# A change to a kernel

A Trainium2 kernel in raw Bass. Each change is traced through the code before it is run; then its result is given, and at the end why.

## The inputs

From the reference program:

~~~python
D_MODEL = 1024
BATCH = 1
SEQ = 256
DEPTH = 2
GRID_W = 64
CTX_LEN = 256
N_MIXERS = 3
N_MOD = 9
D_FF = 2816
MACARON_W = 0.5
NORM_EPS = 1e-6
NEG_INF = -1e9
DA_HEADS = 8
DA_HEAD_DIM = 64
DA_Q_BLOCK = 128
ROPE_BASE = 10000.0
ROPE_PAIRS = DA_HEAD_DIM // 4
NA_HEADS = 16
NA_HEAD_DIM = D_MODEL // NA_HEADS
NA_ROWS = 8
NA_COLS = 16
RW_HEAD = 64
RW_HEADS = D_MODEL // RW_HEAD
RW_DECAY_LORA = 64
RW_AAA_LORA = 64
RW_GATE_LORA = 160
RW_LN_EPS = 64e-5
RMS_EPS = 1e-6
Q_BLOCK = 128
MLA_HEADS = 4
MLA_NOPE = 64
MLA_ROPE = 32
MLA_V = 64
MLA_Q_LORA = 256
MLA_KV_LORA = 128
MLA_WIDTH = MLA_HEADS * MLA_V
ROPE_THETA = 10000.0
GDN_HEADS = 4
GDN_DK = 128
GDN_DV = 128
GDN_CONV = 4
GDN_CHUNK = 64
GDN_WIDTH = GDN_HEADS * GDN_DV
MOBA_HEADS = 4
MOBA_DH = 64
MOBA_BLOCK = 256
MOBA_TOPK = 3
MOBA_WIDTH = MOBA_HEADS * MOBA_DH
T5_BUCKETS = 32
T5_MAX_DIST = 2048
MIX_WIDTH = MLA_WIDTH + GDN_WIDTH + MOBA_WIDTH
IN_COLS = sum(IN_SIZES)
_drawn_inputs = setup_inputs
def setup_inputs(seed=0):
    out = dict(first_inputs(seed))
    for name, value in second_inputs(seed + 1).items():
        if name != "x":
            out[name + "_2"] = value
    return out
def setup_inputs(seed=0):
    import zlib
    import numpy as np
    out = dict(_drawn_inputs(seed))
    spreads = {}
    factors = {'da_subln_g': 3.15,
     'na_rpb': 5.884,
     'norm_w_2': 6.126,
     'mla_q_norm_2': 8.0,
     'mla_kv_norm_2': 8.0,
     'gdn_norm_w_2': 8.0,
     't5_table_2': 3.663,
     'final_norm_w_2': 2.808}
    for name, (base, spread) in spreads.items():
        noise = np.random.default_rng([zlib.crc32(name.encode()), seed]).standard_normal(out[name].shape)
        drawn = base * np.exp(spread * noise) if base else spread * noise
        out[name] = __import__('jax').numpy.asarray(drawn.astype(out[name].dtype))
    for name, factor in factors.items():
        out[name] = (out[name] * factor).astype(out[name].dtype)
    return out
~~~

## The kernel

This version passes the check below. Parts that the changes do not touch are left out, as marked.

~~~python
from contextlib import ExitStack, contextmanager
import numpy as np
import concourse.bass as bass
from concourse import mybir
F32 = mybir.dt.float32
F32R = mybir.dt.float32r
ALU = mybir.AluOpType
ACT = mybir.ActivationFunctionType
AX = mybir.AxisListType
P = 128
D = 1024
DC = D // P
CTX, SEQ = 256, 256
T = CTX + SEQ
TT = T // P
LAYERS = 2
N_MOD = 9
F = 2816
FC = F // P
F0 = 12
SLOT = DC * 256
EPS = 1e-6
ADA_N = 512
ADA_HEAD = 5
GRID_W = 64
ROWS = SEQ // GRID_W
NA_ROWS, NA_COLS = 8, 16
NA_H = 16
RPB_R, RPB_C = 2 * NA_ROWS - 1, 2 * NA_COLS - 1
SPAN = (ROWS - 1) * RPB_C + GRID_W
LAM_INIT = 0.2
NEG = -1e30
IN2 = 3752
MLA_H, NOPE, ROPE, MLA_QK = 4, 64, 32, 96
GH = 4
GN = GH * (SEQ // P)
LEVELS = 7
CONV = 4
TAB = 384
PAD = CONV - 1
CONST_COLS = {}
# ... lines 42 to 104 left out
CONSTS = _constants()
class Tally:
    def __init__(self):
        self.n, self.term = 0, None
    def up(self, k=1):
        self.n += k
        return self.now()
    def now(self):
        return self.n if self.term is None else self.term + self.n
class Banks(Tally):
    def __init__(self, first, count):
        super().__init__()
        self.first, self.count, self.turn = first, count, None
    def take(self):
        bank = self.first + self.n % self.count
        free = self.n // self.count
        if self.turn is not None:
            free = self.turn + free
        return bank, self.up(), free
# ... lines 124 to 126 left out
        before = [t.n for t, _ in tallies]
# ... lines 128 to 139 left out
def build(nc, A, out, const, tab_dram, rows_dram):
    with ExitStack() as ctx:
        def sb(name, shape):
            return ctx.enter_context(nc.sbuf_tensor(name, shape, F32))
        def sem(name):
            return ctx.enter_context(nc.semaphore(name))
        banks = ctx.enter_context(nc.psum_tensor("banks", [P, 8, 512], F32))
        psum = [banks[:, b, :] for b in range(8)]
        hT = sb("hT", [P, DC, T])
        with nc.sbuf_tensor("scratch", [P, 2 * DC * T], F32) as scratch:
            pass
        uR = ctx.enter_context(nc.sbuf_tensor("uR", [P, 2, DC, T], F32R))
        with nc.sbuf_tensor("gR", [P, 2, F0, T], F32R) as gR:
# ... lines 153 to 156 left out
        wh = ctx.enter_context(nc.sbuf_tensor("wh", [P, 2, SLOT], F32R))
        wl = ctx.enter_context(nc.sbuf_tensor("wl", [P, 2, SLOT], F32R))
# ... lines 159 to 163 left out
        lams = sb("lams", [P, 8])
        warm = sb("warm", [P, 1])
        stat = sb("stat", [P, 2, 32])
        diag = sb("diag", [P, T])
        half = sb("half", [P, 2, T])
        with nc.sbuf_tensor("ada_buf", [P, 768 + DC * ADA_N], F32) as ada_buf:
# ... lines 170 to 195 left out
        HH = NA_H // 2
# ... lines 197 to 199 left out
        def c(name):
            a, b = CONST_COLS[name]
            return cst[:, a:b]
# ... lines 203 to 211 left out
        def piece(store, n):
            at[0] += n
            return store[:, at[0] - n:at[0]]
        def three(ap, m):
            return ap.rearrange("p (m n) -> p m n", m=m)
        convin = three(piece(big, 12 * (SEQ + 4)), 12)
# ... lines 218 to 237 left out
        XT = three(piece(big, GN * P), GN)
        Ym = three(piece(big, GN * P), GN)
        LT = three(piece(big, GN * P), GN)
# ... lines 241 to 245 left out
        EG = three(piece(yflat, GH * P), GH)
# ... lines 247 to 256 left out
        def v_norm(l, g):
            return vec[:, 0, (l * 6 + g) * DC:(l * 6 + g + 1) * DC]
        V_C, V_CC, V_NW = 96, 104, 112
        V_FIN, V_SUB, V_Q, V_KV, V_GN = 72, 80, 81, 85, 87
# ... lines 261 to 296 left out
        var_ready = sem("var_ready")
        root_ready = sem("root_ready")
# ... lines 299 to 325 left out
        block = ctx.enter_context(nc.Block())
        def da_items():
            for h in range(8):
                for t in range(TT):
                    nk = CTX if t < CTX // P else T
                    yield dict(
                        q=[bigc[64 * j:64 * j + 64, h, t * P:t * P + P] for j in range(2)],
                        k=[bigc[64 * j:64 * j + 64, 8 + h, 0:nk] for j in range(2)], nk=nk, scale=0.125,
                        v=[vtok[:, kt, h * P:h * P + P] for kt in range(nk // P)], rows=(0, P), cols=t * P)
        def na_items():
            for h in range(NA_H):
                r = 64 * (h % 2)
                for t in range(SEQ // P):
                    yield dict(
                        q=[bigc[r:r + 64, h // 2, CTX + t * P:CTX + t * P + P]], k=[bigc[r:r + 64, 8 + h // 2, :]],
                        nk=T, scale=1.0, na=(h, t),
                        v=[vtok[:, kt, h * 64:h * 64 + 64] for kt in range(TT)], rows=(r, r + 64), cols=t * P)
        def mla_items():
            for h in range(MLA_H):
                r = 64 * (h % 2)
                for t in range(2):
                    nk = (t + 1) * P
                    yield dict(q=[mq[0:MLA_QK, h, t * P:t * P + P]], k=[mk[0:MLA_QK, h, 0:nk]], nk=nk, scale=1.0,
                               bias=brev[:, 4, P * (1 - t):P * (1 - t) + nk],
                               v=[mv[:, kt, h * 64:h * 64 + 64] for kt in range(t + 1)], rows=(r, r + 64), cols=t * P)
        def moba_items():
            for h in range(4):
                r = 64 * (h % 2)
                for t in range(2):
                    nk = (t + 1) * P
                    yield dict(q=[mbq[r:r + 64, h // 2, t * P:t * P + P]], k=[mbk[r:r + 64, h // 2, 0:nk]], nk=nk,
                               scale=1.0, bias=brev[:, h, P * (1 - t):P * (1 - t) + nk],
                               v=[mbv[:, kt, h * 64:h * 64 + 64] for kt in range(t + 1)], rows=(r, r + 64),
                               cols=t * P)
        def item_base(counter, n):
            counter[0] += n
            return counter[0] - n
        HY = [(0, 256), (256, 160), (416, 256)] + [(672 + 256 * b, 256) for b in range(8)] + \
             [(2720, 8), (2728, 256), (2984, 256), (3240, 256), (3496, 256)]
        STAGES = ["ada", "ffn00", "da", "ffn01", "ffn10", "na", "ffn11", "hy0", "hy1"]
        run = STAGES
        ADA_STAGES = ("ffn00", "ffn01", "ffn10")
        ADA_TAIL = [24, 27, 30, 33]
        ADA_TAIL_FIRST = 16
        DA_STEPS = range(-8, 37)
        def da_unit(n):
            g, i = divmod(n + 8, 8)
            return (g, i) if g < 4 else (4, None)
        def da_head(n, after):
            h, r = divmod(n - 3 - after, 4)
            return h if r == 0 and 0 <= h < 8 else None
        def da_products():
            plan, taken, full = {}, 0, 0
            def take(key, counted=1):
                nonlocal taken, full
                full += counted
                plan[key] = (taken % 2, taken // 2, full)
                taken += 1
# ... lines 384 to 396 left out
        GA = da_products()
        def ada_parts(st):
            return (False, True) if st == "ffn10" else (st in ADA_STAGES,) * 2
        SIZES = []
        for st in run:
# ... lines 402 to 408 left out
        U_BEFORE_NA = 5 * 2 * DC
        U_BEFORE_HY1 = U_BEFORE_NA + 2 * DC + 4
        @block.sync
        def _(sp):
# ... lines 413 to 437 left out
            def small_tables():
                sp.wait_ge(line_ready, 1)
                sp.dma_start(tab_dram, tline).then_inc(line_out, 16)
                sp.wait_ge(line_out, 16)
            nblk = Tally()
            def block_in(s, pairs):
                b = nblk.now()
                if not isinstance(b, int) or b >= 2:
                    sp.wait_ge(w_lo, b - 1)
                nblk.up()
                for dst, src in pairs:
                    sp.dma_start(dst, src).then_inc(w_in[s], 16)
# ... lines 450 to 471 left out
            def cut(view, b, width, c0=0):
                if isinstance(b, int):
                    return view[:, :, c0 + b * width:c0 + (b + 1) * width]
                return view[:, :, bass.ds(b * width + c0, width)]
            def slot_of(s, kc, width):
                return wraw[:, s, 0:kc * width].rearrange("p (k n) -> p k n", k=kc)
            def columns(view, kc, width, c0=0):
                m = kc // 2
                return lambda s, b: [(slot_of(s, kc, width)[:, 0:m], cut(view, b, width, c0)[:, 0:m]),
                                     (slot_of(s, kc, width)[:, m:kc], cut(view, b, width, c0)[:, m:kc])]
# ... lines 482 to 487 left out
                        def gates(s, b, k0=k0):
                            slot = wraw[:, s, :].rearrange("p (k a n) -> p k a n", k=DC, a=2)
                            return [(slot[:, :, a], cut(w1, b, P, k0 * P + a * F)) for a in range(2)]
# ... lines 491 to 532 left out
            sp.wait_ge(out_done, 16)
        def rep(ap, m):
            return bass.AP(tensor=ap.tensor, offset=ap.offset, ap=[ap.ap[0], [0, m], ap.ap[1]])
        def wide(ap, m):
            return bass.AP(tensor=ap.tensor, offset=ap.offset, ap=[ap.ap[0], ap.ap[1], [0, m]])
        def shape_of(st):
            return (CTX, [1]) if st in ("ffn11", "na") else (0, [0, 1])
        SUB = {"ffn00": (0, 0), "da": (0, 1), "ffn01": (0, 2), "ffn10": (1, 0), "na": (1, 1), "ffn11": (1, 2)}
        ident, flip, ones, upto = c("ident"), c("flip"), c("ones"), c("upto")
        STEPS = MLA_QK ** -0.5
        SPREAD_AT = [2, 5, 8, 11]
        @block.tensor
        def _(pe):
# ... lines 546 to 549 left out
            def ada_mul(w, landed, value, o=psum[6]):
                n = tl["ada"].now()
                tl["ada"].up()
                pe.wait_ge(landed, value)
                if not isinstance(n, int) or n:
                    pe.wait_ge(ada_rows, n)
                for k in range(DC):
                    for j in range(4):
                        ins = mm(o[32 * j:32 * j + 32, 0:P], sc[:, k, :], w[:, k, j * P:j * P + P],
                                 start=(k == 0), stop=(k == DC - 1))
                ins.then_inc(ada_full, 1)
            def ada_turn(o=psum[7]):
                n = tl["adat"].now()
                tl["adat"].up()
                pe.wait_ge(ada_rows, n + 1)
                if not isinstance(n, int) or n:
                    pe.wait_ge(ada_added, n)
                nc.tensor.transpose(o[:, 0:P], adarow, ident).then_inc(ada_turned, 1)
            def ada_next(carries):
                if carries:
                    n = tl["ada"].now()
                    before = ADA_HEAD + (len(ADA_TAIL) if tl["ada"].n > ADA_TAIL_FIRST else 0)
                    ada_mul(adaw[ADA_HEAD - 1], ada_in[ADA_HEAD - 1], n * 16 + 16 * (2 - before))
            def bank(pool, frees):
                b, full, free = pool.take()
                if not (isinstance(free, int) and free == 0):
                    pe.wait_ge(frees[b - pool.first], free)
                return psum[b]
            def gbank():
                return bank(gemm, gemm_free)
            def sbank():
                return bank(small, small_free)
            def stats(groups, nt):
                o = sbank()
                for g, parts in enumerate(groups):
                    for t in range(nt):
                        for k, a in enumerate(parts):
                            ins = mm(o[:, g * nt + t:g * nt + t + 1], a[:, t * P:t * P + P], ones[:, 0:1],
                                     start=(k == 0), stop=(k == len(parts) - 1))
                ins.then_inc(small_full, 1)
            def spread(n):
                pe.wait_ge(diag_ready, tl["diag"].up())
                o = sbank()
                mm(o[:, 0:n], ones, diag[:, 0:n], start=True, stop=True).then_inc(small_full, 1)
            def prenorm(c0):
                o = sbank()
                for k in range(DC):
                    pe.wait_ge(sq_ready, tl["sq"].up())
                    ins = mm(o[:, 0:T - c0], ones, yT[:, k, c0:T], start=(k == 0), stop=(k == DC - 1))
                ins.then_inc(small_full, 1)
            def postnorm(c0):
                pe.wait_ge(sum_ready, tl["sum"].up())
                stats([[sqsum[:, c0:T]]], (T - c0) // P)
                spread(T - c0)
                tl["sq"].up(DC)
            def product3(o, parts):
                for n, (a, b, wait) in enumerate(parts):
                    if wait is not None:
                        pe.wait_ge(*wait)
                    mm(o, a[0], b[0], start=(n == 0), stop=False)
                    mm(o, a[0], b[1], start=False, stop=False)
                    ins = mm(o, a[1], b[0], start=False, stop=(n == len(parts) - 1))
                return ins
            def weights(s, kc, width):
                pe.wait_ge(w_lo, tl["w"].up())
                return [w[:, s, 0:kc * width].rearrange("p (k n) -> p k n", k=kc) for w in (wh, wl)]
            def both(pair, *at):
                return [x[(slice(None), *at)] for x in pair]
            u2 = (uR[:, 0], uR[:, 1])
            g2 = (gR[:, 0], gR[:, 1])
            def out_proj(src, c0, kc, width, blocks, ready, r0):
                with repeat(pe, blocks // 4, (gemm, 4 * width // P), (tl["w"], 4)) as i:
                    for b in range(4):
                        w = weights(b % 2, kc, width)
                        for j in range(width // P):
                            o = gbank()
                            first = b == 0 and j == 0
                            product3(o[:, 0:T - c0],
                                     [(both(w, k, slice(j * P, j * P + P)), both(src, k, slice(c0, T)),
                                       (ready, r0 + k + 1) if first else None)
                                      for k in range(kc)]).then_inc(gemm_full, 1)
# ... lines 631 to 646 left out
                def turn(i, it):
                    pe.wait_ge(probn_ready, tl["probn"].up())
                    o = sbank()
                    for kt in range(it["nk"] // P):
                        ins = nc.tensor.transpose(o[:, kt * P:kt * P + P], probn[:, i % 2, kt * P:kt * P + P], ident)
                    ins.then_inc(small_full, 1)
                def values(i, it):
                    if i % 4 == 0:
                        b, full, free = opsum.take()
                        obank[0] = psum[b]
                        if opsum.n > 2:
                            pe.wait_ge(o_taken, opsum.n - 2)
                    pe.wait_ge(probT_ready, tl["probT"].up())
                    r0, r1 = it["rows"]
                    for kt, v in enumerate(it["v"]):
                        ins = mm(obank[0][r0:r1, it["cols"]:it["cols"] + P], v, probT[:, i % 2, kt, :],
                                 start=(kt == 0), stop=(kt == len(it["v"]) - 1))
                    ins.then_inc(pv_done, 1)
# ... lines 665 to 681 left out
                def ga(*key):
                    slot, before, _ = GA[key]
                    if before:
                        pe.wait_ge(ga_free[slot], before)
                    return psum[slot]
# ... lines 687 to 759 left out
                def step_v(k=1):
                    pe.wait_ge(v_hyb, tl["vh"].up(k))
                def step_a(k=1):
                    pe.wait_ge(a_act, tl["aa"].up(k))
# ... lines 764 to 884 left out
                def tiles(f):
                    o = gbank()
                    for h in range(GH):
                        pairs = f(h)
                        for k, (a, b) in enumerate(pairs):
                            ins = mm(o[:, h * P:h * P + P], a, b, start=(k == 0), stop=(k == len(pairs) - 1))
                    ins.then_inc(gemm_full, 1)
# ... lines 892 to 939 left out
            for st in run:
# ... lines 941 to 967 left out
                elif st == "da":
# ... lines 969 to 973 left out
                    postnorm(c0)
                elif st == "na":
                    prenorm(0)
                    u0 = tl["u"].n
# ... lines 978 to 990 left out
                    with repeat(pe, 2, (gemm, 8), (tl["w"], 2)) as i:
                        for s in range(2):
                            w = weights(s, DC, 256)
                            for t in range(TT):
                                o = gbank()
                                product3(o[:, 0:256], [(both(u2, k, slice(t * P, t * P + P)), both(w, k), None)
# ... lines 997 to 1002 left out
                    postnorm(c0)
                elif st.startswith("hy"):
                    hybrid(int(st[2]))
            prenorm(CTX)
            pe.wait_ge(v_hyb, tl["vh"].up())
            for t in range(2):
                for g in range(2):
                    o = gbank()
                    for j in range(4):
                        ins = nc.tensor.transpose(o[:, j * P:j * P + P],
                                                  bigc[:, 4 * g + j, CTX + t * P:CTX + t * P + P], ident)
                    ins.then_inc(gemm_full, 1)
        @block.scalar
        def _(act):
            gemm, small = Banks(0, 4), Banks(4, 2)
            own = Tally()
            tl = {k: Tally() for k in ("h", "var", "n", "g", "gm", "sq", "negm", "probn", "pv", "o", "vh", "aa", "head",
                                       "yadd", "w0", "w1", "split", "ada")}
            def do(ins, *signals):
                ins.then_inc(act_step, 1)
                act.wait_ge(act_step, own.up())
                for s in signals:
                    act.sem_inc(s, 1)
            A_ = nc.scalar.activation
            def product(pool=None):
                pool = pool or gemm
                b, full, _ = pool.take()
                act.wait_ge(gemm_full if pool is gemm else small_full, full)
                return psum[b], (gemm_free if pool is gemm else small_free)[b - pool.first]
            def ada_load(carries, n, i):
                if carries:
                    l, c = divmod(n, N_MOD * D // ADA_N)
                    act.dma_start(adaw[ADA_HEAD - 1], ada_cols[l][:, :, bass.ds(i * ADA_N + c * ADA_N, ADA_N)]).then_inc(ada_in[ADA_HEAD - 1], 16)
            def ada_out(o=psum[6], *free):
                n = tl["ada"].now()
                tl["ada"].up()
                act.wait_ge(ada_full, n + 1)
                if not isinstance(n, int) or n:
                    act.wait_ge(ada_turned, n)
                do(A_(adarow, o[:, 0:P], ACT.Copy), ada_rows, *free)
            def warm_root():
                do(A_(warm[:, :], c("ones")[:, 0:1], ACT.Sqrt))
            def root(n):
                act.wait_ge(var_ready, tl["var"].up())
                do(A_(stat[:, 0, 0:n], stat[:, 0, 0:n], ACT.Sqrt), root_ready)
            def root_wide(streams):
                for s in streams:
                    act.wait_ge(var_ready, tl["var"].up())
                    r = rstd[:, s * CTX:s * CTX + SEQ]
                    do(A_(r, r, ACT.Sqrt), root_ready)
            def squares(c0):
                for k in range(DC):
                    act.wait_ge(h_ready, tl["h"].up())
                    A_(yT[:, k, c0:T], hT[:, k, c0:T], ACT.Square).then_inc(sq_ready, 1)
            def shift(l, sub, streams):
                for k in range(DC):
                    for s in streams:
                        act.wait_ge(n_ready, tl["n"].up())
                        a = slice(s * CTX, s * CTX + SEQ)
                        A_(uR[:, 0, k, a], yT[:, k, a], ACT.Identity,
                           bias=mod[:, l, 3 * sub * DC + k, s:s + 1]).then_inc(uh_ready, 1)
            def lead(s, n=SLOT):
                act.wait_ge(gemm_full, gemm.now())
                act.wait_ge(w_in[s], tl["w0" if s == 0 else "w1"].up(32))
                tl["split"].up()
                do(A_(wh[:, s, 0:n], wraw[:, s, 0:n], ACT.Copy), w_hi)
            def lead_next():
                b = tl["split"].n
                if b < len(SIZES):
                    lead(b % 2, SIZES[b])
            def split_heads(c0):
                for k in range(DC):
                    split_head(k, c0)
            def split_head(k, c0):
                act.wait_ge(head_ready, tl["head"].up())
                A_(uR[:, 0, k, c0:T], bigc[:, k, c0:T], ACT.Copy).then_inc(uh_ready, 1)
            def attention(items, spread_at=()):
                items = list(items)
                def exps(i, it):
                    act.wait_ge(negm_ready, tl["negm"].up())
                    if i >= 2:
                        act.wait_ge(probn_ready, tl["probn"].now() + i - 1)
                    for j in range(len(it["q"])):
                        o, free = product()
                        do(A_(prob[:, i % 2, j, 0:it["nk"]], o[:, 0:it["nk"]], ACT.Exp, bias=negm[:, i % 2, 1, j:j + 1],
                              scale=it["scale"], accum_out=rsum[:, i % 2, 0, j:j + 1]), free)
                    act.sem_inc(exp_ready, 1)
                def turned(i, it):
                    o, free = product(small)
                    if i >= 2:
                        act.wait_ge(pv_done, tl["pv"].now() + i - 1)
                    nk = it["nk"]
                    do(A_(probT[:, i % 2, 0:nk // P, :], o[:, 0:nk].rearrange("p (a n) -> p a n", n=P), ACT.Copy),
                       free, probT_ready)
# ... lines 1097 to 1108 left out
                def tail_load(p):
                    l, m = divmod(ADA_TAIL_FIRST + p, N_MOD * D // ADA_N)
                    act.dma_start(adaw[-1],
                                  ada_cols[l][:, :, m * ADA_N:(m + 1) * ADA_N]).then_inc(ada_in[-1], 16)
# ... lines 1113 to 1161 left out
                def step_v(k=1):
                    act.wait_ge(v_hyb, tl["vh"].up(k))
# ... lines 1164 to 1244 left out
                def keep(dst):
                    o, free = product()
                    do(A_(dst, o[:, :].rearrange("p (a n) -> p a n", n=P), ACT.Copy), free, a_act)
# ... lines 1248 to 1278 left out
            for st in run:
                c0, streams = shape_of(st)
                if st in SUB:
                    l, sub = SUB[st]
                    squares(0 if st == "na" else c0)
                    root_wide([0, 1] if st == "na" else streams)
                    small.up()
                    shift(l, sub, [0, 1] if st == "na" else streams)
                if st.startswith("ffn"):
                    w = T - c0
                    one = "p (a n) -> p a n"
                    for part, kc in enumerate((F0, FC - F0)):
                        carries = ada_parts(st)[part]
                        ada, n0 = [(tl["ada"], 1)] if carries else [], tl["ada"].n
                        with repeat(act, kc // 2, (gemm, 4), (own, 6 + len(ada)), (tl["g"], 2), (tl["gm"], 2), (tl["w0"], 32),
                                    (tl["w1"], 32), (tl["split"], 2), *ada) as i:
                            ada_load(carries, n0, i)
                            for s in range(2):
# ... lines 1297 to 1302 left out
                                act.wait_ge(gm_ready, tl["gm"].up())
                                do(A_(gR[:, 0, bass.ds(i * 2 + s, 1), c0:T], half[:, s:s + 1, 0:w], ACT.Copy), gh_ready)
                            if carries:
                                ada_out()
                        if part == 0:
                            with repeat(act, 2, (gemm, 4), (own, 8), (tl["w0"], 64), (tl["w1"], 64),
                                        (tl["split"], 4)) as i:
                                for b in range(4):
                                    o, free = product()
                                    do(A_(yT[:, bass.ds(i * 4 + b, 1), c0:T], o[:, 0:w].rearrange(one, a=1), ACT.Copy),
                                       free)
                                    lead(b % 2)
                    warm_root()
                    for k in range(DC):
# ... lines 1317 to 1319 left out
                        lead_next()
                    root((T - c0) // P)
                    small.up(2)
                elif st in ("da", "na"):
                    if st == "da":
                        da_heads()
                    for which, q0 in enumerate((c0, 0) if st == "na" else ()):
                        with repeat(act, 2, (gemm, 4), (own, 6), (tl["w0"], 32), (tl["w1"], 32), (tl["split"], 2)) as i:
                            for s in range(2):
                                for j in range(2):
                                    o, free = product()
                                    do(A_(bigc[:, bass.ds(i * 4 + (8 * which + 2 * s + j), 1), q0:T],
                                          o[:, 0:T - q0].rearrange("p (a n) -> p a n", a=1), ACT.Copy,
                                          scale=0.125 if st == "na" and which == 0 else 1.0), free, qkv_ready)
                                lead(s)
                    if st == "na":
                        with repeat(act, 2, (gemm, 8), (own, 2), (tl["w0"], 32), (tl["w1"], 32), (tl["split"], 2)) as i:
                            for s in range(2):
                                gemm.up(4)
                                lead(s)
                        attention(na_items())
                        warm_root()
                        split_heads(c0)
                    for k in range(DC):
                        o, free = product()
                        do(A_(yT[:, k, c0:T], o[:, 0:T - c0], ACT.Copy))
                        do(A_(bigc[:, DC + k, c0:T], o[:, 0:T - c0], ACT.Square), free, sq_ready)
                        if k % 2 == 1:
                            lead_next()
                    root((T - c0) // P)
                    small.up(2)
                elif st.startswith("hy"):
                    hybrid(int(st[2]))
            squares(CTX)
            root_wide([1])
            small.up()
            for t in range(2):
                for g in range(2):
                    o, free = product()
                    do(A_(stage[:, t, g * 512:(g + 1) * 512], o[:, :], ACT.Copy), free)
            act.sem_inc(out_ready, 1)
        @block.vector
        def _(dve):
            gemm, small = Banks(0, 4), Banks(4, 2)
            own = Tally()
            tl = {k: Tally() for k in ("root", "silu", "exp", "pv", "aa", "sq", "split", "uh", "gh", "ada")}
            V = nc.vector
            def do(ins, *signals):
                ins.then_inc(vec_step, 1)
                dve.wait_ge(vec_step, own.up())
                for s in signals:
                    dve.sem_inc(s, 1)
            def product(pool=None):
                pool = pool or gemm
                b, full, _ = pool.take()
                dve.wait_ge(gemm_full if pool is gemm else small_full, full)
                return psum[b], (gemm_free if pool is gemm else small_free)[b - pool.first]
            def ada_add(o=psum[7], *free):
                n = tl["ada"].now()
                tl["ada"].up()
                dve.wait_ge(ada_turned, n + 1)
                m = mods[:, 4 * n:4 * n + 4, :] if isinstance(n, int) else mods[:, bass.ds(n * 4, 4), :]
                do(V.tensor_tensor(m, m, o[:, 0:P].rearrange("p (a n) -> p a n", n=32)[:, :, 0:2], ALU.add),
                   ada_added, *free)
            def coef_in(l, sub):
                m = mod[:, l]
                do(stt(coefA[:, 3 * l + sub], m[:, (3 * sub + 1) * DC:(3 * sub + 2) * DC, :], 1.0,
                       wide(v_norm(l, 2 * sub), 2), ALU.add, ALU.mult))
            def coef_out(l, sub):
                m = mod[:, l]
                do(stt(coefG[:, 3 * l + sub], m[:, (3 * sub + 2) * DC:(3 * sub + 3) * DC, :], 1.0 if sub == 1 else 0.5,
                       wide(v_norm(l, 2 * sub + 1), 2)))
            def norm_stats(n, means):
                o, free = product(small)
                for a, b, inv, eps in means:
                    do(V.tensor_scalar(stat[:, 0, a:b], o[:, a:b], inv, eps, ALU.mult, ALU.add))
                dve.sem_inc(free, 1)
                dve.sem_inc(var_ready, 1)
                dve.wait_ge(root_ready, tl["root"].up())
                do(V.reciprocal(stat[:, 1, 0:n], stat[:, 0, 0:n]))
            def diagonal(a, nt):
                do(V.tensor_tensor(diag[:, 0:nt * P].rearrange("p (a n) -> p a n", n=P), rep(ident, nt),
                                   wide(stat[:, 1, a:a + nt], P), ALU.mult), diag_ready)
            def spread(a, nt):
                diagonal(a, nt)
                return product(small)
            def spreads(firsts, nt, use):
                for n, a in enumerate(firsts):
                    if n == 0:
                        diagonal(a, nt)
                    r, free = product(small)
                    if n + 1 < len(firsts):
                        diagonal(firsts[n + 1], nt)
                    use(n, r, free)
            def stt(out_, in0, scalar, in1, op0=ALU.mult, op1=ALU.mult):
                return V.scalar_tensor_tensor(out=out_, in0=in0, scalar=scalar, in1=in1, op0=op0, op1=op1)
            def stream_norm(c0, streams):
                o, free = product(small)
                for s in streams:
                    a = s * CTX
                    do(V.tensor_scalar(rstd[:, a:a + SEQ], o[:, a - c0:a - c0 + SEQ], 1.0 / D, EPS, ALU.mult, ALU.add),
                       var_ready)
                dve.sem_inc(free, 1)
                for s in streams:
                    dve.wait_ge(root_ready, tl["root"].up())
                    r = rstd[:, s * CTX:s * CTX + SEQ]
                    do(V.reciprocal(r, r))
            def prenorm(i6, c0, streams):
                stream_norm(c0, streams)
                l, sub = i6 // 3, i6 % 3
                parts = [(k, s) for k in range(DC) for s in streams]
                for n in range(len(parts) + 2):
                    if n < len(parts):
# ... lines 1433 to 1441 left out
            def rest(s, n=SLOT):
                dve.wait_ge(w_hi, tl["split"].up())
                do(V.tensor_tensor(wl[:, s, 0:n], wraw[:, s, 0:n], wh[:, s, 0:n].bitcast(F32), ALU.subtract), w_lo)
            def rest_next():
                b = tl["split"].n
                if b < len(SIZES):
                    rest(b % 2, SIZES[b])
            def residual(i6, c0, streams, chunks, squares):
                for k in range(DC):
                    chunks(k)
# ... lines 1452 to 1465 left out
                for k in range(DC + 1):
                    if k < DC:
                        for s in streams:
                            a = slice(s * CTX, s * CTX + SEQ)
                            stt(yT[:, k, a], yT[:, k, a], coefG[:, i6, k, s:s + 1],
                                r[:, s * CTX - c0:s * CTX - c0 + SEQ]).then_inc(vec_step, 1)
                            scaled.append(own.up())
                    if k:
                        dve.wait_ge(vec_step, scaled[k * len(streams) - 1])
                        V.tensor_tensor(hT[:, k - 1, c0:T], hT[:, k - 1, c0:T], yT[:, k - 1, c0:T],
                                        ALU.add).then_inc(h_ready, 1)
                dve.sem_inc(free, 1)
            def split_heads(k, c0):
                dve.wait_ge(uh_ready, tl["uh"].up())
                V.tensor_tensor(uR[:, 1, k, c0:T], bigc[:, k, c0:T], uR[:, 0, k, c0:T].bitcast(F32),
                                ALU.subtract).then_inc(on_ready, 1)
            def attention(items, take, spread_at=(), use=None):
                items = list(items)
                def turns(i):
                    return small.n + i + sum(j < i for j in spread_at)
                def table(i, it):
                    h, t = it["na"]
                    if i >= 2:
                        dve.wait_ge(gemm_full, gemm.n)
                    m = maskb[:, t, :].rearrange("p (r n) -> p r n", r=ROWS)
                    raw = rawb[t][h // HH][:, h % HH, 0:1]
                    raw = bass.AP(tensor=raw.tensor, offset=raw.offset, ap=[raw.ap[0], [RPB_C, ROWS], [1, GRID_W]])
                    do(V.tensor_tensor(m, raw, rep(c("win"), ROWS), ALU.mult))
                    do(V.tensor_tensor(m, m, rep(c("notwin"), ROWS), ALU.add), bias_ready)
                def peak(i, it):
                    for j in range(len(it["q"])):
                        o, _ = product()
                        do(V.reduce_max(negm[:, i % 2, 0, j:j + 1], o[:, 0:it["nk"]], AX.X))
                    n = len(it["q"])
                    do(V.tensor_scalar(negm[:, i % 2, 1, 0:n], negm[:, i % 2, 0, 0:n], -it["scale"], None, ALU.mult),
                       negm_ready)
                def normalise(i, it):
                    n, nk, b = len(it["q"]), it["nk"], i % 2
                    dve.wait_ge(exp_ready, tl["exp"].up())
                    do(V.reciprocal(rsum[:, b, 1, 0:n], rsum[:, b, 0, 0:n]))
                    if i >= 2:
                        dve.wait_ge(small_full, turns(i - 2) + 1)
                    if n == 2:
                        do(V.tensor_scalar(lams[:, 5:6], rsum[:, b, 1, 1:2], lams[:, 4:5], None, ALU.mult))
                        do(V.tensor_scalar(prob[:, b, 1, 0:nk], prob[:, b, 1, 0:nk], lams[:, 5:6], None, ALU.mult))
                        do(stt(probn[:, b, 0:nk], prob[:, b, 0, 0:nk], rsum[:, b, 1, 0:1], prob[:, b, 1, 0:nk],
                               ALU.mult, ALU.add), probn_ready)
# ... lines 1513 to 1515 left out
                def output(i):
                    if i % 4 == 3:
                        dve.wait_ge(pv_done, tl["pv"].now() + i + 1)
                        take(i // 4, psum[6 + obank[0] % 2])
                        obank[0] += 1
                if "na" in items[0]:
                    table(0, items[0])
                    table(1, items[1])
                peak(0, items[0])
                for i, it in enumerate(items):
                    if i + 2 < len(items) and "na" in it:
                        table(i + 2, items[i + 2])
                    if i + 1 < len(items):
# ... lines 1529 to 1542 left out
            def da_heads():
                items = list(da_items())
                exp0, pv0 = tl["exp"].n, tl["pv"].n
                for n in DA_STEPS:
# ... lines 1547 to 1552 left out
                    if 0 <= n < len(items):
                        b, nk = n % 2, items[n]["nk"]
                        dve.wait_ge(exp_ready, exp0 + n + 1)
                        do(V.reciprocal(rsum[:, b, 1, 1:2], rsum[:, b, 0, 1:2]))
                        do(stt(lams[:, 5:6], rsum[:, b, 1, 1:2], lams[:, 4:5], sums1[:, n:n + 1]))
                        if n >= 2:
                            dve.wait_ge(tr_full, n - 1)
                        do(stt(probn[:, b, 0:nk], prob[:, b, 1, 0:nk], lams[:, 5:6], prob[:, b, 0, 0:nk], ALU.mult, ALU.add),
                           probn_ready)
                    h = da_head(n, 5)
                    if h is not None:
                        slot, _, full = GA["spread", h]
                        dve.wait_ge(ga_full, full)
                        do(stt(bigc[:, h, :], bigc[:, h, :], lams[:, 6:7], psum[slot]), ga_free[slot], head_ready)
                    h = da_head(n, 2)
                    if h is not None:
                        dve.wait_ge(pv_done, pv0 + 4 * h + 4)
                        do(V.tensor_copy(bigc[:, h, :], psum[7]), o_taken, o_ready)
                    h = da_head(n, 4)
                    if h is not None:
                        dve.wait_ge(root_ready, tl["root"].up())
                        do(V.reciprocal(stat[:, 1, 0:TT], stat[:, 0, 0:TT]))
                        diagonal(0, TT)
                    if i is not None:
                        if 2 <= i < 6:
                            slot, _, full = GA["rot", n]
                            x = bigc[:, 8 * (i // 4) + 2 * g + i % 2, CTX:T]
                            dve.wait_ge(ga_full, full)
                            do(V.tensor_tensor(half[:, 0, 0:SEQ], psum[slot][:, 0:SEQ], c("sin"), ALU.mult), ga_free[slot])
                            do(V.tensor_tensor(x, x, c("cos"), ALU.mult))
                            do(V.tensor_tensor(x, x, half[:, 0, 0:SEQ], ALU.add), rope_ready)
                        if i >= 4:
                            slot, _, full = GA["unit", n]
                            dve.wait_ge(ga_full, full)
                            do(V.tensor_copy(vtok[:, i - 4, g * 256:g * 256 + 256], psum[slot][:, 0:256]), ga_free[slot], v_ready)
                        if i in (1, 3, 7):
                            rest_next()
                    h = da_head(n, 3)
                    if h is not None:
                        slot, _, full = GA["stats", h]
                        es = sums1[:, h * TT:(h + 1) * TT]
                        do(stt(es, es, EPS, es))
                        dve.wait_ge(ga_full, full)
                        do(stt(stat[:, 0, 0:TT], psum[slot][:, 0:TT], 1.0 / P, es, ALU.mult, ALU.add), ga_free[slot], var_ready)
                    for h in range(8):
                        if n == max(24 + h, 4 * h + 8):
# ... lines 1599 to 1606 left out
            def hybrid(l):
                def step_a(k=1):
                    dve.wait_ge(a_act, tl["aa"].up(k))
# ... lines 1610 to 1621 left out
                def convolve(k):
                    for j in range(CONV):
                        w = vec[:, 3, (l * CONV + j) * 12 + k:(l * CONV + j) * 12 + k + 1]
                        x = convin[:, k, j:j + SEQ]
                        if j == 0:
                            do(V.tensor_scalar(cvo[:, k, :], x, w, None, ALU.mult))
                        else:
                            do(stt(cvo[:, k, :], x, w, cvo[:, k, :], ALU.mult, ALU.add))
                for n in range(len(HY)):
                    if 3 <= n <= 8:
                        o, free = product()
                        do(V.tensor_copy(convin[:, 2 * (n - 3):2 * (n - 3) + 2, PAD:PAD + SEQ],
                                         o[:, :].rearrange("p (a n) -> p a n", a=2)), free)
                    elif n == 11:
                        o, free = product()
                        do(V.tensor_copy(gs[:, 0:2, :], o[:, 0:16].rearrange("p (a n) -> p a n", a=2)), free)
                    elif n == 14:
                        o, free = product()
                        do(V.tensor_copy(mbv, o[:, :].rearrange("p (a n) -> p a n", a=2)), free)
# ... lines 1641 to 1646 left out
                def g2(j):
                    return gs[:, j, :].rearrange("p (a n) -> p a n", a=2)
                do(V.tensor_tensor(g2(3), ab, rep(galog[:, l, 1, :], 2), ALU.add))
                do(V.tensor_scalar(gs[:, 4, :], gs[:, 3, :], -1.0, None, ALU.mult))
                do(V.tensor_scalar(gs[:, 5, :], gs[:, 3, :], 0.0, None, ALU.max))
# ... lines 1652 to 1686 left out
                def take(k, o):
                    gate = (mgate if k < 2 else cgate)[:, k % 2, :]
                    do(V.tensor_tensor(yc[:, (0, 1, 6, 7)[k], :], o[:, 0:SEQ], gate, ALU.mult), o_taken)
                def scale_qk(p, r, free):
                    x = cvo[:, 2 * p:2 * p + 2, :]
                    do(stt(x, x, P ** -0.5 if p < 2 else 1.0, r[:, :].rearrange("p (a n) -> p a n", a=2)), free, v_hyb)
# ... lines 1693 to 1711 left out
                for t in range(2):
                    o, free = product()
                    x = LT[:, 4 * t:4 * t + 4, :]
                    do(V.tensor_tensor(x, o[:, :].rearrange("p (a n) -> p a n", n=P), DTm[:, 4 * t:4 * t + 4, :],
                                       ALU.mult), free)
                    do(V.tensor_tensor(x, x, rep(c("strict"), 4), ALU.mult))
                dve.sem_inc(v_hyb, 1)
                for t in range(2):
# ... lines 1720 to 1726 left out
                dve.sem_inc(v_hyb, 1)
                do(V.tensor_tensor(Xm, Ym, rep(c("low0"), GN), ALU.mult))
                do(stt(Xm, Xm, -1.0, rep(ident, GN), ALU.mult, ALU.add))
                gemm.up(2)
                step_a(2)
                def level(m):
                    a = CONST_COLS["lowT"][0] + m * P
                    return rep(cst[:, a:a + P], GN)
                do(V.tensor_tensor(XT, LT, level(0), ALU.mult))
                do(stt(XT, XT, -1.0, rep(ident, GN), ALU.mult, ALU.add))
                do(V.tensor_tensor(LmT, LT, level(1), ALU.mult), v_hyb)
                for m in range(1, LEVELS):
# ... lines 1739 to 1758 left out
                step_a(2)
                norm_stats(8, [(0, 8, 1.0 / P, EPS)])
                def rest_of(k):
                    dve.wait_ge(uh_ready, tl["uh"].up())
                    V.tensor_tensor(uR[:, 1, k:k + 2, CTX:T], yc[:, k:k + 2, :],
                                    uR[:, 0, k:k + 2, CTX:T].bitcast(F32), ALU.subtract).then_inc(u_ready, 1)
                def scale_out(p, r, free):
                    x = oraw[:, 2 * p:2 * p + 2, :]
                    do(stt(x, x, vec[:, 1, V_GN + l:V_GN + l + 1], r[:, :].rearrange("p (a n) -> p a n", a=2)), free)
                    do(V.tensor_tensor(yc[:, 2 + 2 * p:4 + 2 * p, :], x, gz[:, 2 * p:2 * p + 2, :], ALU.mult), v_hyb)
                spreads([0, 4], 4, scale_out)
                for k in (0, 6, 2, 4):
                    rest_of(k)
                for b in range(4):
                    o, free = product()
                    x = hT[:, 2 * b:2 * b + 2, CTX:T]
                    do(V.tensor_tensor(x, x, o[:, :].rearrange("p (a n) -> p a n", a=2), ALU.add), free, h_ready,
                       h_ready)
                    rest_next()
            dve.sem_inc(g_ready, 2)
            do(V.memset(ada_buf[:, 0:DC * 32], 0.0))
            do(V.memset(t5w[0:32, 4:5], 0.0))
            do(V.memset(t5w[32:33, :], 1.0), t5_set)
            o, free = product(small)
            for j, r in enumerate((128, 89, 72, 96)):
                do(V.tensor_copy(vec[:, j, 0:r], o[:, j * P:j * P + r]))
            dve.sem_inc(free, 1)
            dve.sem_inc(vec_ready, 1)
            for l in range(LAYERS):
                do(V.tensor_copy(mod[:, l], wide(vec[:, 1 + l, 0:N_MOD * DC], 2)))
            for k in range(DC):
                o, free = product()
                do(V.tensor_copy(hT[:, k, :], o[:, :]), free, h_ready)
            o, free = product(small)
            do(V.tensor_copy(tline, o[0:5, 0:TAB]), free, line_ready)
            dve.wait_ge(lam_in, 16)
            for j in range(2):
                do(V.tensor_tensor_reduce(half[:, 0, 0:64], lamv[:, 128 * j:128 * j + 64],
                                          lamv[:, 128 * j + 64:128 * j + 128], 1.0, 0.0, ALU.mult, ALU.add,
                                          lams[:, j:j + 1]))
            dve.sem_inc(lam_exp, 1)
            dve.wait_ge(lam_exp, 2)
            do(V.tensor_tensor(lams[:, 4:5], lams[:, 3:4], lams[:, 2:3], ALU.subtract))
            do(V.tensor_scalar(lams[:, 4:5], lams[:, 4:5], -LAM_INIT, None, ALU.add))
            do(V.tensor_scalar(lams[:, 6:7], vec[:, 1, V_SUB:V_SUB + 1], 1.0 - LAM_INIT, None, ALU.mult))
            for n in range(ADA_HEAD - 1):
                ada_add()
            coef_in(0, 0)
            for b in range(2):
                rest_next()
            for st in run:
                c0, streams = shape_of(st)
                if st in SUB:
                    l, sub = SUB[st]
                    both = st == "na"
                    prenorm(3 * l + sub, 0 if both else c0, [0, 1] if both else streams)
                    tl["sq"].up(DC)
                if st.startswith("ffn"):
                    w = T - c0
                    for part, kc in enumerate((F0, FC - F0)):
                        ada = [(tl["ada"], 1)] if ada_parts(st)[part] else []
                        with repeat(dve, kc // 2, (gemm, 4), (own, 6 + len(ada)), (tl["silu"], 2), (tl["gh"], 2),
                                    (tl["split"], 2), *ada) as i:
                            for s in range(2):
# ... lines 1823 to 1830 left out
                                dve.wait_ge(gh_ready, tl["gh"].up())
                                k = bass.ds(i * 2 + s, 1)
                                do(V.tensor_tensor(gR[:, 1, k, c0:T], half[:, s:s + 1, 0:w],
                                                   gR[:, 0, k, c0:T].bitcast(F32), ALU.subtract), g_ready)
# ... lines 1835 to 1839 left out
                    if st == "ffn00":
                        coef_out(0, 0)
                        coef_in(0, 1)
                        coef_out(0, 1)
                    elif st == "ffn01":
                        for sb_ in range(2):
                            coef_in(1, sb_)
                        coef_out(1, 0)
                    elif st == "ffn10":
                        ada_add()
                        coef_out(1, 1)
                        coef_in(1, 2)
                        coef_out(1, 2)
                    def add(k):
                        o, free = product()
                        do(V.tensor_tensor(yT[:, k, c0:T], yT[:, k, c0:T], o[:, 0:w], ALU.add), free, y_added)
                    residual(3 * l + sub, c0, streams, add, sqT)
                elif st in ("da", "na"):
                    if st == "da":
# ... lines 1859 to 1874 left out
                        def take(k, o):
                            do(V.tensor_copy(bigc[:, k, CTX:T], o[:, 0:SEQ]), o_taken, head_ready)
# ... lines 1877 to 1886 left out
INS = ["x", "c", "ctx", "c_ctx", "ada_w", "ada_b", "norm_g", "ffn_w_in", "ffn_w_out", "da_w_in", "da_w_out",
# ... lines 1888 to 1890 left out
def kernel(**inputs):
# ... lines 1892 to 1895 left out
    for name in INS:
        a = np.ascontiguousarray(inputs[name])
        arrays[f"in_{name}"] = a
        A[name] = nc.dram_tensor(f"in_{name}", a.shape, F32, kind="ExternalInput").ap()
    arrays["in_constants"] = CONSTS
    const = nc.dram_tensor("in_constants", CONSTS.shape, F32, kind="ExternalInput").ap()
    tab = nc.dram_tensor("distance_lines", (5, TAB), F32).ap()
    out = nc.dram_tensor("out_rows", (1, SEQ, D), F32, kind="ExternalOutput").ap()
    rows = nc.dram_tensor("adaln_rows", (LAYERS, 2, N_MOD * D), F32).ap()
# ... lines 1905 to 1908 left out
~~~

## The check

Each version is built for the chip and then run in the instruction-level simulator with its race detector on. The run must end, and the outputs must be finite and agree with the reference within bounds. A version can fail by a data race, a semaphore race, a deadlock, NaN or inf, wrong values, a read of memory that it has not written, or a refusal by the build. The simulator fills memory that was never written with NaN and refuses most reads of bytes that still belong to an earlier tile.

## Change 1, to the kernel above

~~~diff
--- before.py
+++ after.py
@@ -1044,7 +1044,6 @@
                 do(A_(warm[:, :], c("ones")[:, 0:1], ACT.Sqrt))
             def root(n):
                 act.wait_ge(var_ready, tl["var"].up())
-                do(A_(stat[:, 0, 0:n], stat[:, 0, 0:n], ACT.Sqrt), root_ready)
             def root_wide(streams):
                 for s in streams:
                     act.wait_ge(var_ready, tl["var"].up())
@@ -1358,6 +1357,23 @@
                     o, free = product()
                     do(A_(stage[:, t, g * 512:(g + 1) * 512], o[:, :], ACT.Copy), free)
             act.sem_inc(out_ready, 1)
+        @block.gpsimd
+        def _(pool):
+            def root(n):
+                pool.wait_ge(var_ready, var.up())
+                nc.gpsimd.tensor_tensor(stat[:, 1, 0:n], stat[:, 0, 0:n], rep(lams[:, 7:8], n)[:, :, 0], ALU.pow).then_inc(root_ready, 1)
+            var = Tally()
+            for st in run:
+                c0, streams = shape_of(st)
+                if st in SUB:
+                    var.up(len([0, 1] if st == "na" else streams))
+                    if st == "da":
+                        for h in range(8):
+                            root(TT)
+                    root((T - c0) // P)
+                elif st.startswith("hy"):
+                    var.up()
+                    root(4); root(16); root(8)
         @block.vector
         def _(dve):
             gemm, small = Banks(0, 4), Banks(4, 2)
@@ -1396,7 +1412,6 @@
                 dve.sem_inc(free, 1)
                 dve.sem_inc(var_ready, 1)
                 dve.wait_ge(root_ready, tl["root"].up())
-                do(V.reciprocal(stat[:, 1, 0:n], stat[:, 0, 0:n]))
             def diagonal(a, nt):
                 do(V.tensor_tensor(diag[:, 0:nt * P].rearrange("p (a n) -> p a n", n=P), rep(ident, nt),
                                    wide(stat[:, 1, a:a + nt], P), ALU.mult), diag_ready)
@@ -1571,7 +1586,6 @@
                     h = da_head(n, 4)
                     if h is not None:
                         dve.wait_ge(root_ready, tl["root"].up())
-                        do(V.reciprocal(stat[:, 1, 0:TT], stat[:, 0, 0:TT]))
                         diagonal(0, TT)
                     if i is not None:
                         if 2 <= i < 6:
@@ -1777,6 +1791,7 @@
                     rest_next()
             dve.sem_inc(g_ready, 2)
             do(V.memset(ada_buf[:, 0:DC * 32], 0.0))
+            do(V.memset(lams[:, 7:8], -0.5))
             do(V.memset(t5w[0:32, 4:5], 0.0))
             do(V.memset(t5w[32:33, :], 1.0), t5_set)
             o, free = product(small)
~~~

### Trace

1. Hunks, in order.
 - ACT `root(n)`: the Sqrt on `stat[:, 0, 0:n]` goes, and with it one `act_step` increment and the ACT `root_ready` increment. The `var_ready` wait stays.
 - New `@block.gpsimd`: its own tally `var`; reads `stat[:, 0, 0:n]` and `lams[:, 7:8]` broadcast n times, writes `stat[:, 1, 0:n]`, increments `root_ready`.
 - DVE `norm_stats`: the reciprocal into `stat[:, 1]` goes; the `root_ready` wait stays.
 - DVE `da_heads`: the same removal for `TT` columns.
 - DVE opening: a memset of `lams[:, 7:8]` to -0.5.
 No PSUM bank and no new space is touched.

2. Arithmetic. Before: sqrt in place in row 0, then reciprocal into row 1. After: row 0 to the power -0.5 into row 1. The consumer is `wide(stat[:, 1, a:a + nt], P)` in `diagonal`, which reads row 1 only. No printed line reads the square root in row 0 afterwards. The inputs are a sum or a mean of squares plus eps, or `psum[slot] * 1/P + es` with `es` = EPS times a squared sum, so the base is positive. The value is the same up to rounding.

3. Operands. Is the exponent operand well formed? `rep` gives `[ap[0], [0, n], ap[1]]`, here [P, n, 1]; `[:, :, 0]` leaves [P, n] with step 0. The output and first input are [P, n] with step 1. `lams` has 8 columns, so column 7 is inside. All three operands are F32 in SBUF starting at partition 0. GPSIMD may not touch PSUM, and none is here. The Trainium skill names a GPSIMD `tensor_tensor` as an ordinary elementwise instruction; it does not say whether `pow` is among its ALU operations. That stays a small open risk for the build.

4. Who writes column 7? `do(V.memset(lams[:, 7:8], -0.5))` runs near the start of the DVE stream and `do` waits on `vec_step`. Other printed uses of `lams` on DVE are `j:j+1` for j = 0, 1, then 3, 2, 4, 5 and 6. The ACT side of `lam_exp` is left out. The first `var_ready` increment comes in the first `prenorm`, later on the same DVE stream, after the memset's completed wait. Pool reads only behind that increment, so the bytes are written and ordered.

5. Pool's `var_ready` counts, by hand. DVE's `stream_norm` signals once per stream. `ffn00`: streams [0, 1], so `var.up(2)` reaches 2; then `root(4)` waits for 3. `da`: up 2 gives 5; eight `root(4)` wait for 6 to 13; the last `root(4)` waits for 14. `ffn01` gives 16, then 17; `ffn10` gives 19, then 20. `na`: the code takes 2 streams, giving 22, then `root(2)` waits for 23, because `T - c0` = 256. DVE's `na` calls `prenorm` with `[0, 1]`, which agrees. `ffn11`: one stream, 24, then `root(2)` waits for 25. Each `hy`: up 1, then 4, 16 and 8 columns. The printed `norm_stats(8, ...)` matches the last; the calls for 4 and 16 are in the left-out part of `hybrid`. The final `root_wide([1])` belongs to ACT alone.

6. Does ACT's own count survive? `root` still does `tl["var"].up()`, so later `root_wide` waits keep their targets. The dropped `do` removes both the increment and the `own.up()`, so `act_step` targets stay aligned. DVE's removed and added `do` calls balance in the same way. These calls stand outside the printed `repeat` loops, so the constants such as `(own, 6 + len(ada))` are unaffected.

7. `root_ready` now has two producers, ACT's `root_wide` and Pool's `root`. Can DVE's wait be met by the wrong one? DVE waits for every `stream_norm` root before going on. For value 3: Pool acts only after `var_ready` reaches 3, which DVE signals after having waited for `root_ready` 2. Going back, `root_wide` of the next stage needs `var_ready` 4, signalled after DVE waited for `root_ready` 3. In `da_heads`, the `da_head(n, 4)` block waits at step 7 + 4h, while `da_head(n, 3)` signals at step 6 + 4h; the next signal is at 10 + 4h. One Pool root is outstanding at a time. The increments of the two engines are thus chained through DVE, and no wait is ambiguous.

8. Data order on `stat`. Read after write: row 0 is written under `do`, whose wait finishes before `var_ready` is incremented. Row 1 is written by the instruction that carries `.then_inc(root_ready, 1)`, a completion signal, which DVE waits on before `diagonal`. Write after read: `diagonal` is itself waited for by `do`; the next row 0 write and the next `var_ready` follow it on DVE. In `spreads` all diagonals are issued before the next `norm_stats`. Consecutive Pool instructions are no barrier between Q7 cores by the skill's GPSIMD page, but each Pool root is separated by a DVE wait on the previous one's completion.

9. Removed ordering: DVE's wait on `root_ready` used to imply that ACT had finished all its compute before its root. Does any DVE access depend on that? In `residual`, DVE scales `yT` in place after ACT has copied or squared it. ACT signals `sq_ready` after the copy and square in `da`/`na`, DVE keeps a `sq` tally, and PE's `postnorm` waits on `sum_ready` before stats; the DVE lines that consume `sq_ready` are left out. In `da_heads`, the scaling of `bigc[:, h, :]` stands behind `ga_full` of the spread, and the statistics before it come from PE. In `hybrid`, `step_a(2)` precedes `norm_stats(8, ...)`, covering `oraw`; the other sites are partly left out. No printed access is left unordered.

10. Deadlock? Pool waits only on DVE, DVE waits on Pool after signalling, and ACT's leftover waits are met by the same signals. The names `rep`, `shape_of`, `SUB`, `run` and `lams` exist in `build`; `var` is assigned before the first call of `root`. No other printed gpsimd block exists.

11. Weighing. No certain fault follows from the printed lines. The riskiest new access is Pool's write of `stat[:, 1, 0:n]` against DVE's `diagonal`; it is closed by `.then_inc(root_ready, 1)` with `dve.wait_ge(root_ready, tl["root"].up())`. The remaining risks are the legality of `pow` on this engine and an ACT-to-DVE ordering hidden in the left-out parts. The forecast is a pass.

Verdict before the run: it passes the check (chance of passing: 76 in 100).

### Result

The version passed the check.

## Why change 1 passed

A near version produced NaN or inf:

~~~text
NonfiniteError: banks has 9 nonfinite elements, 0.01373291015625%
~~~

From that version to this one:

~~~diff
--- before.py
+++ after.py
@@ -1362,5 +1362,5 @@
             def root(n):
                 pool.wait_ge(var_ready, var.up())
-                nc.gpsimd.tensor_tensor(stat[:, 1, 0:n], stat[:, 0, 0:n], bass.AP(tensor=warm.tensor if hasattr(warm,'tensor') else warm, offset=0, ap=[[1,P],[0,n]]), ALU.pow).then_inc(root_ready, 1)
+                nc.gpsimd.tensor_tensor(stat[:, 1, 0:n], stat[:, 0, 0:n], rep(lams[:, 7:8], n)[:, :, 0], ALU.pow).then_inc(root_ready, 1)
             var = Tally()
             for st in run:
@@ -1792,4 +1792,5 @@
             dve.sem_inc(g_ready, 2)
             do(V.memset(ada_buf[:, 0:DC * 32], 0.0))
+            do(V.memset(lams[:, 7:8], -0.5))
             do(V.memset(t5w[0:32, 4:5], 0.0))
             do(V.memset(t5w[32:33, :], 1.0), t5_set)
~~~

`root` on Pool now does a square root and a reciprocal in one `ALU.pow`, so its result rests on the exponent operand. `rep(lams[:, 7:8], n)[:, :, 0]` reads a column that `do(V.memset(lams[:, 7:8], -0.5))` fills. `do` waits for that memset, and every `var_ready` increment Pool waits on comes later on the same DVE stream. Row 1 of `stat` then holds base to the power -0.5, which `diagonal` reads behind the `root_ready` wait.

The near version took its exponent from `warm` and had no memset. The only printed write of `warm` is `warm_root`, the Sqrt of a `ones` column, so 1.0 if that constant is what its name says. In the printed stages `warm_root` stands before the statistics that lead to Pool's first root. The likely course is therefore that the mean square itself, not its inverse root, became the scale, and values grew until they overflowed. The message fits: `banks has 9 nonfinite elements` at 0.01373291015625% is 9 of 65536, one bank of 128 by 512, too few for an exponent column that was NaN on every partition. The message names no instruction. The deciding rule, an exponent of -0.5 written before its first read, comes from the code.

The trace in hindsight. Step 4 decided it, with step 2: column 7 is written with -0.5 before the first `var_ready`, and -0.5 replaces the removed pair. Recounted, step 5's targets stand: 3, then 6 to 13, 14, 17, 20, 23 and 25; step 7's signals at 6 + 4h and waits at 7 + 4h also agree with `da_head`.

Step 2's claim about the inputs and step 5's 4- and 16-column calls rest partly on left-out lines of `hybrid`; step 9 rests on left-out `sq_ready` consumers. The result settles step 3's doubt for this build and simulator, which take `pow` on Pool, and step 9's for the race detector. A run on a chip: not run.

To carry over. When a root and a reciprocal are folded into one power on another engine, check which instruction writes the exponent bytes, with which value, and which wait orders that write before the first read. Recount both producers of a shared semaphore as well.
